# A change to a kernel

A Trainium2 kernel in raw Bass. Each change is traced through the code before it is run; then its result is given, and at the end why.

## The inputs

From the reference program:

~~~python
D_MODEL = 1024
BATCH = 1
SEQ = 512
DEPTH = 1
GRID_W = 64
CTX_LEN = 256
EPS = 1e-6
ROPE_BASE = 10000.0
RET_HEADS = 4
RET_DK = 128
RET_DV = 256
RET_CHUNK = 128
RET_QK_W = RET_HEADS * RET_DK
RET_V_W = RET_HEADS * RET_DV
DIFF_HEADS = 8
DIFF_D = 64
DIFF_QK_W = DIFF_HEADS * 2 * DIFF_D
DIFF_V_W = DIFF_HEADS * 2 * DIFF_D
Q_BLOCK = 128
IN_WIDTHS = (RET_QK_W, RET_QK_W, RET_V_W, RET_V_W, DIFF_QK_W, DIFF_QK_W, DIFF_V_W, D_MODEL, D_MODEL)
IN_COLS = 2 * RET_QK_W + 2 * RET_V_W + 2 * DIFF_QK_W + DIFF_V_W + 2 * D_MODEL
PEER_HEADS = 8
PEER_NKEYS = 128
PEER_EXPERTS = PEER_NKEYS * PEER_NKEYS
PEER_DKEY = 256
PEER_HALF = PEER_DKEY // 2
PEER_TOPK = 16
PEER_TOK_BLOCK = 128
kernel_name = 'hybrid_retention_diffattn_peer_dit_block'
_drawn_inputs = setup_inputs
def setup_inputs(seed: int = 0) -> dict:
    key = jax.random.key(seed)
    ks = jax.random.split(key, 23)
    f32 = jnp.float32
    def nrm(k, shape, s):
        return jax.random.normal(k, shape, f32) * s
    def gain(k, shape):
        return 1.0 + 0.05 * jax.random.normal(k, shape, f32)
    decay_base = -5.0 - jnp.arange(RET_HEADS, dtype=f32)
    return {
        'x': nrm(ks[0], (BATCH, SEQ, D_MODEL), 1.0),
        'c': nrm(ks[1], (BATCH, D_MODEL), 1.0),
        'ctx': nrm(ks[2], (BATCH, CTX_LEN, D_MODEL), 1.0),
        'c_ctx': nrm(ks[3], (D_MODEL,), 1.0),
        'w_mod': nrm(ks[4], (DEPTH, D_MODEL, 6 * D_MODEL), 0.5 * D_MODEL ** -0.5),
        'b_mod': nrm(ks[5], (DEPTH, 6 * D_MODEL), 0.02),
        'pre_mix_g': gain(ks[6], (DEPTH, D_MODEL)),
        'post_mix_g': gain(ks[7], (DEPTH, D_MODEL)),
        'pre_ffn_g': gain(ks[8], (DEPTH, D_MODEL)),
        'post_ffn_g': gain(ks[9], (DEPTH, D_MODEL)),
        'w_in': nrm(ks[10], (DEPTH, D_MODEL, IN_COLS), D_MODEL ** -0.5),
        'ret_decay_fwd': decay_base[None] + nrm(ks[11], (DEPTH, RET_HEADS), 0.1),
        'ret_decay_bwd': decay_base[None] + nrm(ks[12], (DEPTH, RET_HEADS), 0.1),
        'ret_gn_g': gain(ks[13], (DEPTH, RET_V_W)),
        'diff_lambda': nrm(ks[14], (DEPTH, 4, DIFF_D), 0.1),
        'diff_gn_g': gain(ks[15], (DEPTH, DIFF_V_W)),
        'w_br_ret': nrm(ks[16], (DEPTH, RET_V_W, D_MODEL), RET_V_W ** -0.5),
        'w_br_diff': nrm(ks[17], (DEPTH, DIFF_V_W, D_MODEL), DIFF_V_W ** -0.5),
        'w_out': nrm(ks[18], (DEPTH, D_MODEL, D_MODEL), D_MODEL ** -0.5),
        'peer_w_q': nrm(ks[19], (DEPTH, D_MODEL, PEER_HEADS * PEER_DKEY), D_MODEL ** -0.5),
        'peer_sub_keys': nrm(ks[20], (DEPTH, PEER_HEADS, 2, PEER_NKEYS, PEER_HALF), PEER_HALF ** -0.5),
        'peer_u': nrm(ks[21], (DEPTH, PEER_EXPERTS, D_MODEL), D_MODEL ** -0.5),
        'peer_v': nrm(ks[22], (DEPTH, PEER_EXPERTS, D_MODEL), D_MODEL ** -0.5),
    }
def setup_inputs(seed=0):
    import zlib
    import numpy as np
    out = dict(_drawn_inputs(seed))
    spreads = {}
    factors = {'post_ffn_g': 3.795}
    for name, (base, spread) in spreads.items():
        noise = np.random.default_rng([zlib.crc32(name.encode()), seed]).standard_normal(out[name].shape)
        drawn = base * np.exp(spread * noise) if base else spread * noise
        out[name] = jnp.asarray(drawn.astype(out[name].dtype))
    for name, factor in factors.items():
        out[name] = (out[name] * factor).astype(out[name].dtype)
    return out
~~~

## The kernel

This version passes the check below. Parts that the changes do not touch are left out, as marked.

~~~python
import math
from contextlib import ExitStack
import numpy as np
import concourse.bass as bass
from concourse import mybir
F32 = mybir.dt.float32
U32 = mybir.dt.uint32
ACT = mybir.ActivationFunctionType
ALU = mybir.AluOpType
AX = mybir.AxisListType
P = 128
D = 1024
KT = D // P
T = 512
TC = 256
TA = T + TC
NT = T // P
# ... lines 18 to 21 left out
RH, RDK, RDV = 4, 128, 256
DH, DD = 8, 64
# ... lines 24 to 29 left out
GR0 = DV0 + DH * 2 * DD
PH, PK, TOPK = 8, 128, 16
PDK = 256
USLOTS = VSLOTS = 8
NDIAG = 4
V_CREDIT = 32
LAG_W = (NT - 1) * P
M1W = 2 * NT * P - P
M2W = T + TC - P
WCOL = 896
ROPE_W = 384
# ... lines 41 to 44 left out
def shape_constants():
# ... lines 46 to 48 left out
    dist = np.concatenate([np.maximum(d1, 0), np.maximum(-d1, 0), d2 + TC, T - d2], axis=1)
# ... lines 50 to 58 left out
    rope = np.concatenate(table(RDK // 4) + table(DD // 4), axis=1)
    return small.astype(np.float32), dist.astype(np.float32), rope.astype(np.float32)
def build(nc, x, ctx, c_pair, w_mod, rows, w_in, decays, lam, w_br_ret, w_br_diff, w_out,
          w_q, keys, peer_u, peer_v, small, dist, rope, out, debug=None):
# ... lines 63 to 65 left out
    ps = es.enter_context(nc.psum_tensor("ps", [P, 8, 512], F32))
    wring = sb("wring", 2 * KT * WCOL)
    region_y = sb("region_ab", 2 * NT * D)
    region_o = sb("region_o", NT * D)
    region_z = sb("region_z", NT * D)
    region_u = sb("region_u", KT * TA)
    work = sb("work", 8 * D)
    tables = sb("tables", 2 * M1W + 3 * M2W + M1W)
    rope_t = sb("rope_t", NT * ROPE_W)
    small_t = sb("small_t", P + 16)
    vT = sb("vT", NROWS)
# ... lines 77 to 82 stand in the diff
    y_sb = region_y[:, 0:NT * D].rearrange("p (t n) -> p t n", t=NT)
    sg_sb = region_y[:, NT * D:].rearrange("p (t n) -> p t n", t=NT)
    onT = region_y[:, NT * D:].rearrange("p (k t) -> p k t", k=KT)
    x_in = region_y[:, 0:NTA * D].rearrange("p (t n) -> p t n", t=NTA)
    m_sb = y_sb
    x_again = sg_sb
    o_sb = region_o[:, :].rearrange("p (t n) -> p t n", t=NT)
    x1 = o_sb
    zT = region_z[:, :].rearrange("p (k t) -> p k t", k=KT)
    f_sb = region_z[:, :].rearrange("p (t n) -> p t n", t=NT)
    gate = work[:, :].rearrange("p (n t c) -> p n t c", n=4, t=NT)
    uslot = work[:, :].rearrange("p (s n) -> p s n", s=USLOTS)
    vslot = region_y[:, :].rearrange("p (s n) -> p s n", s=VSLOTS)
    d_pos, d_neg = tables[:, 0:M1W], tables[:, M1W:2 * M1W]
    c_fwd, c_bwd = tables[:, 2 * M1W:2 * M1W + M2W], tables[:, 2 * M1W + M2W:2 * M1W + 2 * M2W]
    mask1 = tables[:, 2 * M1W + 2 * M2W:3 * M1W + 2 * M2W]
    mask2 = tables[:, 3 * M1W + 2 * M2W:3 * M1W + 3 * M2W]
    row_gf, row_ga, row_af, row_bf = (tables[:, i * D:(i + 1) * D] for i in range(4))
# ... lines 101 to 126 left out
    csil = piece(stat, 2 * KT).rearrange("p (k j) -> p k j", j=2)
    eps_t = piece(stat, 1)
    ss, rms, rstd = piece(stat, 8), piece(stat, 8), piece(stat, 8)
    modv = piece(stat, 32).rearrange("p (k j) -> p k j", j=2)
    scaleA = piece(stat, 2 * KT).rearrange("p (k j) -> p k j", j=2)
# ... lines 132 to 136 left out
    colv = piece(stat, 4 * KT).rearrange("p (v k) -> p v k", v=4)
    ssq, rmsq, rq = (piece(stat, 2 * NT * DH) for _ in range(3))
    assert at[0] <= 672, at[0]
    rowsT = work[:, 0:P]
    lamb = work[:, P:P + 256]
# ... lines 142 to 148 stand in the diff
    top_f = piece(peer_t, 32).rearrange("p (a n) -> p a n", a=2)
    left = piece(peer_t, 256).rearrange("p (a n) -> p a n", a=2)
    cand = piece(peer_t, 256)
    cand2 = piece(peer_t, 256)
    fin_v = piece(peer_t, 16)
    pos = piece(peer_t, 16, U32)
    ab_i = piece(peer_t, 32, U32).rearrange("p (a n) -> p a n", a=2)
    ab_f = piece(peer_t, 32)
    hot = piece(peer_t, 512)
    ij = piece(peer_t, 32).rearrange("p (a n) -> p a n", a=2)
    idxs = piece(peer_t, NT * 16, U32).rearrange("p (t n) -> p t n", t=NT)
    logit = piece(peer_t, NT * 16).rearrange("p (t n) -> p t n", t=NT)
    dots = piece(peer_t, 32).rearrange("p (b n) -> p b n", b=2)
    gel = piece(peer_t, 32).rearrange("p (b n) -> p b n", b=2)
    soft = piece(peer_t, 32).rearrange("p (b n) -> p b n", b=2)
    ssum, sinv = piece(peer_t, 2), piece(peer_t, 2)
# ... lines 165 to 175 stand in the diff
    def s(name):
        if name not in made:
            made[name] = es.enter_context(nc.semaphore(name))
        return made[name]
    stood = {}
    def stand(eng, name):
        eng.sem_inc(s("stood_" + name), 1)
    w_in_v = w_in.rearrange("(k p) n -> p k n", p=P)
    w_mod_v = w_mod.rearrange("(p k) n -> p k n", k=KT)
    br_v = [w.rearrange("(k p) n -> p k n", p=P) for w in (w_br_ret, w_br_diff, w_out)]
    w_q_v = w_q.rearrange("(k p) n -> p k n", p=P)
# ... lines 187 to 189 left out
    C1 = 512
    block = es.enter_context(nc.Block())
    @block.sync
    def _(sp):
        def load(dst, src, name):
            return sp.dma_start(dst, src).then_inc(s(name), 16)
# ... lines 196 to 212 stand in the diff
        def diff_load(h, b):
            for j, base in enumerate((DQ0, DK0, DV0)):
# ... lines 215 to 222 stand in the diff
                ret_load(2 * i + b, b)
        for b in range(2):
            sp.wait_ge(s("r_proj"), 10 * (RH - 1 + b))
            diff_load(b, b)
        with sp.Fori(1, DH // 2) as i:
            for b in range(2):
                sp.wait_ge(s("diff_w_used"), 2 * i + b - 1)
                diff_load(2 * i + b, b)
        for n in range(4):
            b = n % 2
            if n < 2:
# ... lines 234 to 256 stand in the diff
            sp.wait_ge(s("y_ready"), t + 1)
            load(out_v[:, t, :], acc[:, t, :], "stored")
        sp.wait_ge(s("stored"), NT * 16)
    @block.tensor
    def _(pe):
        def product(out_ap, lhs, rhs, n=KT):
            for k in range(n):
# ... lines 264 to 276 stand in the diff
        for t in range(NTA):
            pe.wait_ge(s("xn_ready"), t + 1)
            if t >= 2:
                pe.wait_ge(s("ut_act"), t - 1)
                pe.wait_ge(s("ut_dve"), t - 1)
            for k in range(KT):
                last = pe.transpose(ps[:, 2 * (t % 2) + k // 4, (k % 4) * P:(k % 4 + 1) * P],
                                    x_in[:, t, k * P:(k + 1) * P], ident)
            last.then_inc(s("x_turned"), 1)
        pe.wait_ge(s("ut_act"), NTA)
        pe.wait_ge(s("ut_dve"), NTA)
        with pe.Fori(0, RH // 2) as i:
            for b in range(2):
                h = 2 * i + b
                def turn(t):
# ... lines 292 to 297 left out
                    pe.transpose(ps[:, 4 - t % 2, P:2 * P], rot[:, t % 2, P:2 * P], ident).then_inc(s("r_turned"), 1)
                for u in range(NTA + NT):
# ... lines 300 to 306 left out
                    product(ps[:, 6 + u % 2, 0:hi - lo], lambda k: uT[:, k, t * P:(t + 1) * P],
                            lambda k: W[b][:, k, lo:hi]).then_inc(s("r_proj"), 1)
# ... lines 309 to 321 left out
        def project(h, b, t):
            pe.wait_ge(s("d_tfree"), 6 * h + t + 1)
            lo = 0 if t < NT else P
            product(ps[:, 6 + t % 2, lo:3 * P], lambda k: uT[:, k, t * P:(t + 1) * P],
                    lambda k: W[b][:, k, lo:3 * P]).then_inc(s("d_proj"), 1)
        def turn_d(h, t):
            pe.wait_ge(s("d_took"), 6 * h + t + 1)
            pe.wait_ge(s("d_vcopied"), 6 * h + t + 1)
            for a in range(0 if t < NT else 1, 2):
                last = pe.transpose(ps[:, 6 + t % 2, a * P:(a + 1) * P], rot[:, t % 2, a * P:(a + 1) * P], ident)
            last.then_inc(s("d_turned"), 1)
# ... lines 333 to 345 left out
        def head(h, b, weights):
            for t in range(NT):
# ... lines 348 to 356 left out
                if weights is not None:
                    last = mod(h + 1, 1 - b, t)
                    if t == NT - 1:
                        last.then_inc(s("diff_w_used"), 1)
# ... lines 361 to 380 left out
        for j in range(4):
            last = mod(0, 0, j)
        last.then_inc(s("diff_w_used"), 1)
        turn_d(0, NTA - 1)
        first_scores(0, 0)
        with pe.Fori(0, DH // 2 - 1) as i:
            head(2 * i, 0, (s("diff_w_1"), 64 * i + 64))
# ... lines 388 to 400 stand in the diff
                if n >= 2:
                    pe.wait_ge(s("row_copied"), n - 1)
                for k in range(4):
                    pe.wait_ge(s("diag8"), 4 * n + k + 1)
                    pe.matmul(ps[:, 6 + n % 2, k * P:(k + 1) * P], ones[:, :], row_diag[:, k, :],
                              start=True, stop=True).then_inc(s("row_mm"), 1)
        for n in range(2 * NT):
            t, src = n % NT, (y_sb if n < NT else o_sb)
            pe.wait_ge(s("branch_normed"), n + 1)
            if n >= 2:
# ... lines 411 to 422 stand in the diff
            for b in range(2):
                pe.wait_ge(s(f"br_w_{b}"), 16 * n + 16)
                src = zT if b == 0 else onT
# ... lines 426 to 432 stand in the diff
                pe.wait_ge(s("m_copied"), t - 1)
            for k in range(KT):
                last = pe.transpose(ps[:, 2 * (t % 2) + k // 4, (k % 4) * P:(k % 4 + 1) * P], m_sb[:, t, k * P:(k + 1) * P], ident)
# ... lines 436 to 474 stand in the diff
            for e in range(TOPK):
                pe.wait_ge(s(f"v_in_{e % VSLOTS}"), 32 * n + 16 * (e // VSLOTS) + 16)
                pe.wait_ge(s("diag_ready"), TOPK * n + e + 1)
                for half in range(2):
                    last = pe.matmul(ps[:, 2 * (t % 2) + half, :], diag[:, e % NDIAG, :],
# ... lines 480 to 488 stand in the diff
                if t == 0:
                    pe.wait_ge(s("topk_done"), NT * h + NT)
                    queries(h + 1)
        for t in range(NT):
            weighted_sum(PH - 1, t)
    @block.scalar
    def _(act):
        def do(out_ap, in_ap, func=ACT.Copy, **kw):
            return act.activation(out_ap, in_ap, func, **kw)
        act.wait_ge(s("ld_c"), 16)
        do(csig, cin, ACT.Sigmoid).then_inc(s("csig"), 1)
# ... lines 500 to 507 left out
        do(rms[:, 0:NTA], ss[:, 0:NTA], ACT.Sqrt, scale=1.0 / D, bias=eps_t).then_inc(s("x_rms"), 1)
        act.wait_ge(s("ld_dec"), 16)
        do(dec_e, dec, ACT.Exp, scale=math.log(2.0)).then_inc(s("dec_e"), 1)
        act.wait_ge(s("lam_sums"), 1)
        do(lexp, lsum, ACT.Exp).then_inc(s("lam_exp"), 1)
        act.wait_ge(s("dec_y"), 1)
        do(dec_l, dec_y, ACT.Ln).then_inc(s("dec_ln"), 1)
        act.wait_ge(s("mod_ready"), 1)
        for t in range(NTA):
            act.wait_ge(s("x_turned"), t + 1)
            j = 0 if t < NT else 1
            for k in range(4):
                last = do(uT[:, k, t * P:(t + 1) * P], ps[:, 2 * (t % 2), k * P:(k + 1) * P], ACT.Identity,
                          scale=scaleA[:, k, j:j + 1], bias=modv[:, k, j:j + 1])
            last.then_inc(s("ut_act"), 1)
        act.sem_inc(s("r_tfree"), 2)
        act.sem_inc(s("r_yfree"), 2)
        act.wait_ge(s("ld_dist"), 16)
        act.wait_ge(s("dec_ready"), 1)
        with act.Fori(0, RH // 2) as i:
            for b in range(2):
                h = 2 * i + b
                act.wait_ge(s("r_dist"), h + 1)
                do(mask1, mask1, ACT.Exp).then_inc(s("r_mask"), 1)
                do(mask2, mask2, ACT.Exp).then_inc(s("r_mask"), 1)
                do(aT[:, 0:2, :].rearrange("p a n -> p (a n)")[:, 0:M2W],
                   aT[:, 0:2, :].rearrange("p a n -> p (a n)")[:, 0:M2W], ACT.Exp).then_inc(s("r_mask"), 1)
                def copy_t(t):
# ... lines 536 to 538 left out
                    last = do(kT[:, t * P:(t + 1) * P], ps[:, 4 - t % 2, P:2 * P])
                    last.then_inc(s("r_tfree"), 1)
                for u in range(NTA + NT):
                    act.wait_ge(s("r_proj"), 10 * h + u + 1)
                    if u < NTA:
                        act.wait_ge(s("r_took"), 10 * h + u + 3)
                        lo = 2 * RDK if u < NT else RDK
                        do(v_sb[:, u, :], ps[:, 6 + u % 2, lo:lo + RDV]).then_inc(s("r_vcopied"), 1)
                    else:
                        if u >= NTA + 2:
                            act.wait_ge(s("r_took"), 10 * h + u + 1)
                        do(eg[:, u % 2, :], ps[:, 6 + u % 2, 0:RDV], ACT.Exp, scale=-1.0).then_inc(s("r_eg"), 1)
                    if 1 <= u <= NTA:
                        copy_t(u - 1)
                for t in range(NT):
                    act.wait_ge(s("r_ystat"), NT * h + t + 1)
                    stand(act, "act")
                    do(y_sb[:, t, bass.ds(h * RDV, RDV)], ps[:, 3 + 2 * (t % 2), 0:RDV]).then_inc(s("r_yfree"), 1)
        act.sem_inc(s("d_tfree"), 2)
        act.sem_inc(s("d_exp"), 2)
        act.sem_inc(s("d_ofree"), 1)
        def copy_v(h, b, u):
            act.wait_ge(s("d_took"), 6 * h + u + 1)
            do(v_d[b][:, u, :], ps[:, 6 + u % 2, 2 * P:3 * P]).then_inc(s("d_vcopied"), 1)
        def copy_qk(h, b, t):
# ... lines 564 to 566 left out
            do(kTd[b][:, t * P:(t + 1) * P], ps[:, 6 + t % 2, P:2 * P]).then_inc(s("d_tfree"), 1)
# ... lines 568 to 573 left out
        def exps(h, t):
            for a in range(2):
                act.wait_ge(s("d_max"), 2 * (NT * h + t) + a + 1)
                table = ps[:, 2 * a:2 * a + 2, :].rearrange("p b n -> p (b n)")[:, 0:TA]
                do(prob[:, t % 2, a, :], table, ACT.Exp, scale=DD ** -0.5,
                   bias=nbias[:, 2 * (t % 2) + a:2 * (t % 2) + a + 1],
                   accum_out=rsum[:, 2 * (t % 2) + a:2 * (t % 2) + a + 1]).then_inc(s("d_exp"), 1)
        def head(h, b, ahead):
            exps(h, 0)
            for t in range(NT):
# ... lines 584 to 586 left out
                do(dT[:, :], ps[:, 4:6, :].rearrange("p b n -> p (b n)")[:, 0:TA]).then_inc(s("d_acopied"), 1)
                if t + 1 < NT:
                    exps(h, t + 1)
                elif ahead:
                    copy_qk(h + 1, 1 - b, NTA - 1)
                act.wait_ge(s("d_o"), NT * h + t + 1)
                stand(act, "act")
                do(o_sb[:, t, bass.ds(h * P, P)], ps[:, 5, 256:384], scale=rinv[:, 2 * (t % 2):2 * (t % 2) + 1])\
# ... lines 595 to 598 left out
        with act.Fori(0, DH // 2 - 1) as i:
            for b in range(2):
                head(2 * i + b, b, True)
        head(DH - 2, 0, True)
        head(DH - 1, 1, False)
        act.sem_inc(s("g_free"), 4)
# ... lines 605 to 647 stand in the diff
            do(gel[:, b, :], dots[:, b, :], ACT.Gelu)
            act.drain()
# ... lines 650 to 672 stand in the diff
        dve.memset(eps_t, EPS).then_inc(s("eps_set"), 1)
        dve.memset(ones[:, :], 1.0)
        dve.wait_ge(s("csig"), 1)
        tt(csil, cin.rearrange("p (k j) -> p k j", j=2), csig.rearrange("p (k j) -> p k j", j=2), ALU.mult)\
# ... lines 677 to 679 left out
        tt(lamp.rearrange("p (a n) -> p a n", a=2), lam4[:, :, 0, :], lam4[:, :, 1, :], ALU.mult)
        dve.drain()
        dve.tensor_reduce(lsum, lamp.rearrange("p (a n) -> p a n", a=2), AX.X, ALU.add).then_inc(s("lam_sums"), 1)
        dve.wait_ge(s("x_rms"), 1)
        dve.reciprocal(rstd[:, 0:NTA], rms[:, 0:NTA])
        dve.drain()
        for t in range(NTA):
            ts(x_in[:, t, :], x_in[:, t, :], rstd[:, t:t + 1], None, ALU.mult).then_inc(s("xn_ready"), 1)
        dve.wait_ge(s("dec_e"), 1)
        ts(dec_y, dec_e, -1.0, 1.0, ALU.mult, ALU.add).then_inc(s("dec_y"), 1)
# ... lines 690 to 699 left out
        tt(dec_l, dec_l, dec_r, ALU.mult).then_inc(s("dec_ready"), 1)
# ... lines 701 to 707 left out
        dve.wait_ge(s("mod1_used"), 4)
        tt(modv, modps[:, 0:16, :], vT[:, B_MOD:B_MOD + 16].unsqueeze(2).to_broadcast([P, 16, 2]), ALU.add)
        dve.drain()
        stt(scaleA, modv[:, 8:16, :], 1.0, vT[:, PRE_MIX:PRE_MIX + 8].unsqueeze(2).to_broadcast([P, 8, 2]),
            ALU.add, ALU.mult).then_inc(s("mod_ready"), 1)
        ts(vT[:, DIFF_GN:DIFF_GN + 8], vT[:, DIFF_GN:DIFF_GN + 8], 1.0 - LAM_INIT, None, ALU.mult)
        dve.drain()
        for t in range(NTA):
            dve.wait_ge(s("x_turned"), t + 1)
            j = 0 if t < NT else 1
            for k in range(4, KT):
                last = ts(uT[:, k, t * P:(t + 1) * P], ps[:, 2 * (t % 2) + 1, (k - 4) * P:(k - 3) * P],
                          scaleA[:, k, j:j + 1], modv[:, k, j:j + 1], ALU.mult, ALU.add)
            last.then_inc(s("ut_dve"), 1)
# ... lines 722 to 734 left out
        dve.sem_inc(s("r_took"), 2)
        dve.sem_inc(s("r_masked"), 3)
        dve.wait_ge(s("ld_rope"), 16)
        dve.wait_ge(s("ld_dist"), 16)
        with dve.Fori(0, RH // 2) as i:
            for b in range(2):
# ... lines 741 to 748 left out
                stt(mask1, d_pos, lf, mask1, ALU.mult, ALU.add).then_inc(s("r_dist"), 1)
                for u in range(NTA + NT):
                    t = u % NTA
                    bank = ps[:, 6 + u % 2, :]
                    if u < NTA:
                        dve.drain()
                        dve.wait_ge(s("r_proj"), 10 * h + u + 1)
                        if u < NT:
                            rotate(t, bank[:, 0:2 * RDK], 2, RDK // 4, 0).then_inc(s("r_took"), 1)
                        else:
                            cp(rot[:, t % 2, P:2 * P], bank[:, 0:P]).then_inc(s("r_took"), 1)
                    else:
# ... lines 761 to 766 left out
                        tt(sg_sb[:, t, bass.ds(h * RDV, RDV)], bank[:, 0:RDV], e, ALU.mult).then_inc(s("r_took"), 1)
# ... lines 768 to 770 left out
                for j in range(NTA):
# ... lines 772 to 774 left out
                    tt(aT[:, j, :], ps[:, j % 3, :], m, ALU.mult).then_inc(s("r_masked"), 1)
                for t in range(NT):
                    dve.wait_ge(s("r_y"), NT * h + t + 1)
                    stand(dve, "dve")
                    dve.bn_stats(bn6[:, bass.ds((h * NT + t) * 6, 6)], ps[:, 3 + 2 * (t % 2), 0:RDV]).then_inc(s("r_ystat"), 1)
        def take(h, t):
            bank = ps[:, 6 + t % 2, :]
            dve.drain()
            dve.wait_ge(s("d_proj"), 6 * h + t + 1)
            if t < NT:
                rotate(t, bank[:, 0:2 * P], 4, DD // 4, 256).then_inc(s("d_took"), 1)
            else:
                cp(rot[:, t % 2, P:2 * P], bank[:, P:2 * P]).then_inc(s("d_took"), 1)
# ... lines 788 to 791 left out
        def head_d(h, ahead):
            for t in range(NT):
                for a in range(2):
# ... lines 795 to 799 left out
                    ts(nbias[:, q:q + 1], rmx[:, q:q + 1], -(DD ** -0.5), None, ALU.mult).then_inc(s("d_max"), 1)
# ... lines 801 to 826 left out
        dve.sem_inc(s("q_sq"), 1)
# ... lines 828 to 840 left out
        for t in range(NT):
            y3 = y_sb[:, t, :].rearrange("p (h n) -> p h n", h=RH)
            tt(y3, y3, mv3[:, :, t, 0:1].to_broadcast([P, RH, RDV]), ALU.subtract)
            dve.drain()
            tt(y3, y3, rq_r[:, :, t:t + 1].to_broadcast([P, RH, RDV]), ALU.mult)
            dve.drain()
            tt(y_sb[:, t, :], y_sb[:, t, :], sg_sb[:, t, :], ALU.mult).then_inc(s("branch_normed"), 1)
        for t in range(NT):
            o3 = o_sb[:, t, :].rearrange("p (h n) -> p h n", h=DH)
            tt(o3, o3, rq[:, 16 + t * DH:16 + (t + 1) * DH].unsqueeze(2).to_broadcast([P, DH, P]), ALU.mult)\
                .then_inc(s("branch_normed"), 1)
        for n in range(32):
            if n >= 4:
                dve.wait_ge(s("row_mm"), n - 3)
            k = n % 4
            ts(row_diag[:, k, :], ident, colv[:, n // 8, n % 8:n % 8 + 1], None, ALU.mult).then_inc(s("diag8"), 1)
        dve.wait_ge(s("branch_normed"), 2 * NT)
# ... lines 858 to 864 stand in the diff
        dve.wait_ge(s("g_free"), 16 + 4)
        with dve.Fori(0, 2) as n:
            for b in range(2):
                for t in range(NT):
                    dve.wait_ge(s("br_proj"), 8 * n + 4 * b + t + 1)
                    g = gate[:, bass.ds(n + 2 * b, 1), t, :].rearrange("p o c -> p (o c)")
                    tt(g, ps[:, 4 * b + t, :], g, ALU.mult).then_inc(s("br_free"), 1)
                    if b == 1:
                        g0 = gate[:, bass.ds(n, 1), t, :].rearrange("p o c -> p (o c)")
                        dve.wait_ge(s("br_free"), 8 * n + 4 * b + t + 9)
# ... lines 875 to 884 stand in the diff
            stt(x1[:, t, :], x1[:, t, :], rstd[:, t:t + 1], row_ga, ALU.mult, ALU.mult)
            dve.drain()
            tt(x1[:, t, :], x1[:, t, :], x_again[:, t, :], ALU.add).then_inc(s("x1_ready"), 1)
            dve.wait_ge(s("x1_rms"), t + 1)
            dve.reciprocal(rstd[:, 4 + t:5 + t], rms[:, 4 + t:5 + t])
            dve.drain()
            stt(f_sb[:, t, :], x1[:, t, :], rstd[:, 4 + t:5 + t], row_af, ALU.mult, ALU.mult)
            dve.drain()
            tt(f_sb[:, t, :], f_sb[:, t, :], row_bf, ALU.add).then_inc(s("f_ready"), 1)
# ... lines 894 to 903 stand in the diff
            for a in range(2):
                dve.max(top_v[:, a, 0:8], sc[a])
            dve.drain()
            for a in range(2):
# ... lines 908 to 915 left out
            tt(cand.rearrange("p (i j) -> p i j", i=TOPK), top_v[:, 0, :].unsqueeze(2).to_broadcast([P, TOPK, TOPK]),
               top_v[:, 1, :].unsqueeze(1).to_broadcast([P, TOPK, TOPK]), ALU.add)
            dve.drain()
            dve.sem_inc(s("topk_done"), 1)
# ... lines 920 to 933 left out
            cp(ab_f, ab_i.rearrange("p a n -> p (a n)"))
            dve.drain()
            hot3 = hot.rearrange("p (m j) -> p m j", j=TOPK)
            hot4 = hot.rearrange("p (a m j) -> p a m j", a=2, j=TOPK)
            tt(hot3, ab_f.unsqueeze(2).to_broadcast([P, 32, TOPK]), iota16.unsqueeze(1).to_broadcast([P, 32, TOPK]), ALU.is_equal)
            dve.drain()
            tt(hot4, hot4, top_f.unsqueeze(2).to_broadcast([P, 2, TOPK, TOPK]), ALU.mult)
            dve.drain()
# ... lines 942 to 954 stand in the diff
            accumulate(t + 2)
            dve.wait_ge(s("gelu_done"), n + 1)
            dve.reciprocal(sinv[:, b:b + 1], ssum[:, b:b + 1])
            dve.drain()
            stt(wgt[:, b, :], gel[:, b, :], sinv[:, b:b + 1], soft[:, b, :], ALU.mult, ALU.mult).then_inc(s("w_ready"), 1)
# ... lines 960 to 989 stand in the diff
            for k in range(USLOTS):
                e = half * USLOTS + k
                pool.wait_ge(s(kind + "_used"), TOPK * n + e + 1 + need)
                stand(pool, "pool")
                pool.indirect_dma_start(out=dst[:, k, :], out_offset=None, in_=table,
                                        in_offset=bass.IndirectOffsetOnAxis(ap=idxs[:, t, e:e + 1], axis=0))\
                    .then_inc(s(f"{kind}_in_{k}"), 16)
        def u_rows(n, t, half):
            if half == 0:
                pool.wait_ge(s("idx_ready"), n + 1)
                stand(pool, "pool")
            rows_of(peer_u[:, :], uslot, n, t, half, "u", 0)
        def v_rows(n, t, half):
            rows_of(peer_v[:, :], vslot, n, t, half, "v", V_CREDIT - VSLOTS)
        for half in range(2):
# ... lines 1005 to 1017 left out
def kernel(**inputs):
# ... lines 1019 to 1022 left out
    small, dist, rope = shape_constants()
# ... lines 1024 to 1041 left out
~~~

## The check

Each version is built for the chip and then run in the instruction-level simulator with its race detector on. The run must end, and the outputs must be finite and agree with the reference within bounds. A version can fail by a data race, a semaphore race, a deadlock, NaN or inf, wrong values, a read of memory that it has not written, or a refusal by the build. The simulator fills memory that was never written with NaN and refuses most reads of bytes that still belong to an earlier tile.

## Change 1, to the kernel above

~~~diff
--- before.py
+++ after.py
@@ -77,6 +77,8 @@
     stat = sb("stat", 672)
     ones = sb("ones", P)
     W = [wring[:, i * KT * WCOL:(i + 1) * KT * WCOL].rearrange("p (k n) -> p k n", k=KT) for i in range(2)]
+    WC = [r[:, 0:KT * 512].rearrange("p (k n) -> p k n", k=KT)
+          for r in (wring[:, 0:KT * 512], wring[:, KT * WCOL:KT * (WCOL + 512)], region_z, region_u)]
     ident, iota16 = small_t[:, 0:P], small_t[:, P:P + 16]
     uT = region_u[:, :].rearrange("p (k t) -> p k t", k=KT)
     mT = fT = region_u[:, 0:KT * T].rearrange("p (k t) -> p k t", k=KT)
@@ -142,7 +144,8 @@
     lamp = work[:, P + 256:P + 384]
     row_diag = tables[:, 4 * D:4 * D + 512].rearrange("p (b n) -> p b n", b=4)
     square_u = region_y[:, NTA * D:].rearrange("p (b n) -> p b n", b=2)
-    peer_t = wring[:, 7680:10240]
+    beside = [wring[:, KT * 512:KT * WCOL], wring[:, KT * (WCOL + 512):]]
+    peer_t = beside[0][:, 0:2560]
     at[0] = 0
     top_v = piece(peer_t, 32).rearrange("p (a n) -> p a n", a=2)
     top_i = piece(peer_t, 32, U32).rearrange("p (a n) -> p a n", a=2)
@@ -165,11 +168,11 @@
     wgt = piece(peer_t, 32).rearrange("p (b n) -> p b n", b=2)
     diag = piece(peer_t, NDIAG * P).rearrange("p (b n) -> p b n", b=NDIAG)
     assert at[0] <= 2560, at[0]
-    wq_t = wring[:, 0:KT * PDK].rearrange("p (k n) -> p k n", k=KT)
-    keys_t = wring[:, 2048:2048 + 256].rearrange("p (a n) -> p a n", a=2)
-    keysT = wring[:, 2304:2304 + 256].rearrange("p (a n) -> p a n", a=2)
-    pqT = wring[:, 2560:2560 + 1024].rearrange("p (a n) -> p a n", a=2)
-    acc = wring[:, 3584:3584 + NT * D].rearrange("p (t n) -> p t n", t=NT)
+    keys_t = beside[0][:, 2560:2816].rearrange("p (a n) -> p a n", a=2)
+    keysT = beside[0][:, 2816:3072].rearrange("p (a n) -> p a n", a=2)
+    wq_t = beside[1][:, 0:KT * PDK].rearrange("p (k n) -> p k n", k=KT)
+    pqT = beside[1][:, KT * PDK:KT * PDK + 1024].rearrange("p (a n) -> p a n", a=2)
+    acc = wring[:, 0:NT * D].rearrange("p (t n) -> p t n", t=NT)
     square_b = rope_t[:, 0:D]
     modps = ps[:, 5, 416:512].rearrange("p (c j) -> p c j", j=2)
     made = {}
@@ -196,17 +199,12 @@
         load(cin, c_pair.rearrange("(p k) j -> p (k j)", k=KT), "ld_c")
         load(small_t[:, :], small, "ld_small")
         load(rowsT[0:NROWS, :], rows, "ld_rows")
-        for b in range(2):
-            load(W[b][:, :, 0:C1], w_mod_v[:, :, b * C1:(b + 1) * C1], f"w_mod1_{b}")
         load(x_in[:, 0:NT, :], x_v, "ld_x")
         load(x_in[:, NT:NTA, :], ctx_v, "ld_ctx")
         load(dec, decays.partition_broadcast(P), "ld_dec")
         load(lamb, lam.partition_broadcast(P), "ld_lam")
-        for b in range(2):
-            sp.wait_ge(s("mod1_used"), b + 1)
-            load(W[b][:, :, 0:C1], w_mod_v[:, :, (2 + b) * C1:(3 + b) * C1], f"w_mod1_{b}")
-        load(rope_t[:, :].rearrange("p (t n) -> p t n", t=NT), rope.rearrange("(t p) n -> p t n", p=P), "ld_rope")
-        load(tables[:, 0:2 * M1W + 2 * M2W], dist, "ld_dist")
+        for n in range(4):
+            load(WC[n], w_mod_v[:, :, n * C1:(n + 1) * C1], f"w_mod1_{n}")
         def ret_load(h, b):
             for dst, base, width in ((0, RQ0, RDK), (RDK, RK0, RDK), (2 * RDK, RV0, RDV), (2 * RDK + RDV, RG0, RDV)):
                 load(W[b][:, :, dst:dst + width], w_in_v[:, :, bass.ds(h * width + base, width)], f"ret_w_{b}")
@@ -215,8 +213,11 @@
                 load(W[b][:, :, j * P:(j + 1) * P], w_in_v[:, :, bass.ds(h * P + base, P)], f"diff_w_{b}")
             load(W[b][:, :, 3 * P:3 * P + C1], w_mod_v[:, :, bass.ds(h * C1 + 4 * C1, C1)], f"diff_w_{b}")
         for b in range(2):
-            sp.wait_ge(s("mod1_used"), 3 + b)
+            sp.wait_ge(s("mod1_used"), 1 + b)
             ret_load(b, b)
+            if b == 0:
+                load(rope_t[:, :].rearrange("p (t n) -> p t n", t=NT), rope.rearrange("(t p) n -> p t n", p=P), "ld_rope")
+                load(tables[:, 0:2 * M1W + 2 * M2W], dist, "ld_dist")
         with sp.Fori(1, RH // 2) as i:
             for b in range(2):
                 sp.wait_ge(s("r_proj"), 20 * i + 10 * b - 10)
@@ -234,23 +235,22 @@
                 sp.wait_ge(s("diff_w_used"), DH - 1 + b)
             else:
                 sp.wait_ge(s("g_proj"), 4 * (b + 1))
-            load(W[b][:, :, 0:C1], w_in_v[:, :, n * C1 + GR0:(n + 1) * C1 + GR0], f"gate_w_{b}")
+            load(WC[b], w_in_v[:, :, n * C1 + GR0:(n + 1) * C1 + GR0], f"gate_w_{b}")
+        load(wq_t, w_q_v[:, :, 0:PDK], "ld_wq")
+        load(keys_t, keys[0].rearrange("a k d -> k a d"), "ld_wq")
         for n in range(2):
             for b in range(2):
                 if n == 0:
                     sp.wait_ge(s("g_proj"), 4 * (3 + b))
                 else:
                     sp.wait_ge(s("br_proj"), 4 * (b + 1))
-                load(W[b][:, :, 0:C1], br_v[b][:, :, n * C1:(n + 1) * C1], f"br_w_{b}")
+                load(WC[b], br_v[b][:, :, n * C1:(n + 1) * C1], f"br_w_{b}")
         for b in range(2):
             sp.wait_ge(s("br_proj"), 8 + 4 * (b + 1))
-            load(W[b][:, :, 0:C1], br_v[2][:, :, b * C1:(b + 1) * C1], f"out_w_{b}")
+            load(WC[b], br_v[2][:, :, b * C1:(b + 1) * C1], f"out_w_{b}")
         load(x_again, x_v, "ld_x2")
-        sp.wait_ge(s("mix"), 2 * NT)
-        load(wq_t, w_q_v[:, :, 0:PDK], "ld_wq")
-        load(keys_t, keys[0].rearrange("a k d -> k a d"), "ld_wq")
         with sp.Fori(0, PH - 1) as h:
-            sp.wait_ge(s("q_proj"), 2 * h + 2)
+            sp.wait_ge(s("q_proj"), 2 * h + 2 * NT)
             load(wq_t, w_q_v[:, :, bass.ds(h * PDK + PDK, PDK)], "ld_wq")
             load(keys_t, keys[bass.ds(h + 1, 1)].rearrange("o a k d -> k (o a) d"), "ld_wq")
         for t in range(NT):
@@ -264,13 +264,11 @@
                 last = pe.matmul(out_ap, lhs(k), rhs(k), start=(k == 0), stop=(k == n - 1))
             return last
         pe.wait_ge(s("csil_ready"), 1)
-        with pe.Fori(0, 2) as i:
-            for b in range(2):
-                pe.wait_ge(s(f"w_mod1_{b}"), 16 * i + 16)
-                for j in range(4):
-                    last = product(modps[:, bass.ds((2 * i + b) * 4 + j, 1), :].rearrange("p c j -> p (c j)"),
-                                   lambda k: W[b][:, k, j * P:(j + 1) * P], lambda k: csil[:, k, :])
-                last.then_inc(s("mod1_used"), 1)
+        for n in range(4):
+            pe.wait_ge(s(f"w_mod1_{n}"), 16)
+            for j in range(4):
+                last = product(modps[:, n * 4 + j, :], lambda k: WC[n][:, k, j * P:(j + 1) * P], lambda k: csil[:, k, :])
+            last.then_inc(s("mod1_used"), 1)
         pe.wait_ge(s("ld_rows"), 16)
         pe.wait_ge(s("ld_small"), 16)
         pe.transpose(ps[:, 4, 0:NROWS], rowsT[0:NROWS, :], small_t[0:NROWS, 0:NROWS]).then_inc(s("rows_turned"), 1)
@@ -388,13 +386,15 @@
             head(2 * i + 1, 1, (s("diff_w_0"), 64 * i + 128))
         head(DH - 2, 0, (s("diff_w_1"), 32 * DH))
         head(DH - 1, 1, None)
-        with pe.Fori(0, 2) as i:
-            for b in range(2):
-                pe.wait_ge(s(f"gate_w_{b}"), 16 * i + 16)
-                for t in range(NT):
-                    pe.wait_ge(s("g_free"), 4 * (2 * i + b) + t + 1)
-                    last = product(ps[:, t, :], lambda k: uT[:, k, t * P:(t + 1) * P], lambda k: W[b][:, k, 0:C1])
-                    last.then_inc(s("g_proj"), 1)
+        def gate_chunk(n):
+            b = n % 2
+            pe.wait_ge(s(f"gate_w_{b}"), 16 * (n // 2) + 16)
+            for t in range(NT):
+                pe.wait_ge(s("g_free"), 4 * n + t + 1)
+                product(ps[:, t, :], lambda k: uT[:, k, t * P:(t + 1) * P], lambda k: WC[b][:, k, :])\
+                    .then_inc(s("g_proj"), 1)
+        for n in range(3):
+            gate_chunk(n)
         for v in range(4):
             for half in range(2):
                 n = 2 * v + half
@@ -411,12 +411,11 @@
                 pe.wait_ge(s("branch_copied"), n - 1)
             elif n == 1:
                 pe.wait_ge(s("row_copied"), 8)
-            if n == 0:
-                pe.wait_ge(s("g_free"), 16 + 2)
-            bank = 6 * (n % 2)
             for k in range(KT):
-                last = pe.transpose(ps[:, bank + k // 4, (k % 4) * P:(k % 4 + 1) * P], src[:, t, k * P:(k + 1) * P], ident)
+                last = pe.transpose(ps[:, 4 + 2 * (n % 2) + k // 4, (k % 4) * P:(k % 4 + 1) * P],
+                                    src[:, t, k * P:(k + 1) * P], ident)
             last.then_inc(s("branch_turned"), 1)
+        gate_chunk(3)
         pe.wait_ge(s("branch_copied"), 2 * NT)
         pe.wait_ge(s("g_free"), 16 + 4)
         with pe.Fori(0, 2) as n:
@@ -426,7 +425,7 @@
                 for t in range(NT):
                     pe.wait_ge(s("br_free"), 8 * n + 4 * b + t + 1)
                     product(ps[:, 4 * b + t, :], lambda k: src[:, k, t * P:(t + 1) * P],
-                            lambda k: W[b][:, k, 0:C1]).then_inc(s("br_proj"), 1)
+                            lambda k: WC[b][:, k, :]).then_inc(s("br_proj"), 1)
         for t in range(NT):
             pe.wait_ge(s("m_ready"), NT + t + 1)
             if t >= 2:
@@ -436,39 +435,54 @@
             last.then_inc(s("m_turned"), 1)
         for b in range(2):
             pe.wait_ge(s(f"out_w_{b}"), 16)
-        def turn_f(t):
+        def keys_of(h, bank):
+            pe.wait_ge(s("ld_wq"), 32 * h + 32)
+            for a in range(2):
+                last = pe.transpose(ps[:, bank, a * P:(a + 1) * P], keys_t[:, a, :], ident)
+            last.then_inc(s("keys_turned"), 1)
+        def queries_of_tile(t):
             pe.wait_ge(s("f_ready"), t + 1)
-            if t >= 2:
-                pe.wait_ge(s("f_copied"), t - 1)
             for k in range(KT):
-                last = pe.transpose(ps[:, 2 * (t % 2) + k // 4, (k % 4) * P:(k % 4 + 1) * P], f_sb[:, t, k * P:(k + 1) * P], ident)
+                last = pe.transpose(ps[:, k // 4, (k % 4) * P:(k % 4 + 1) * P], f_sb[:, t, k * P:(k + 1) * P], ident)
             last.then_inc(s("f_turned"), 1)
+            pe.wait_ge(s("f_copied"), t + 1)
+            if t == 0:
+                pe.wait_ge(s("keys_copied"), 1)
+            for a in range(2):
+                product(ps[:, 2 + a, 0:P], lambda k: wq_t[:, k, a * P:(a + 1) * P],
+                        lambda k: fT[:, k, t * P:(t + 1) * P]).then_inc(s("q_proj"), 1)
+            if t in (1, 2):
+                pe.wait_ge(s("topk_done"), t)
+            for a in range(2):
+                pe.wait_ge(s("q_copied"), 2 * t + a + 1)
+                last = pe.matmul(ps[:, 6 + a, t * P:(t + 1) * P], pqT[:, a, t * P:(t + 1) * P], keysT[:, a, :],
+                                 start=True, stop=True)
+            last.then_inc(s("scored"), 1)
+        keys_of(0, 6)
         for t in range(NT):
             pe.wait_ge(s("m_copied"), t + 1)
-            if t >= 2:
-                pe.wait_ge(s("mix_out"), 2 * (t - 1))
             for n in range(2):
-                product(ps[:, 4 + 2 * (t % 2) + n, :], lambda k: mT[:, k, t * P:(t + 1) * P],
-                        lambda k: W[n][:, k, 0:C1]).then_inc(s("mix"), 1)
-        for t in range(NT):
-            turn_f(t)
+                if t >= 1:
+                    pe.wait_ge(s("mix_out"), 2 * (t - 1) + n + 1)
+                product(ps[:, 4 + n, :], lambda k: mT[:, k, t * P:(t + 1) * P],
+                        lambda k: WC[n][:, k, :]).then_inc(s("mix"), 1)
+            if t >= 1:
+                queries_of_tile(t - 1)
+        queries_of_tile(NT - 1)
         def queries(h):
-            pe.wait_ge(s("ld_wq"), 32 * h + 32)
-            for a in range(2):
-                last = pe.transpose(ps[:, 4, a * P:(a + 1) * P], keys_t[:, a, :], ident)
-            last.then_inc(s("keys_turned"), 1)
+            keys_of(h, 4)
             for a in range(2):
                 if a == 1:
-                    pe.wait_ge(s("q_copied"), 2 * h + 1)
+                    pe.wait_ge(s("q_copied"), 2 * (h + NT - 1) + 1)
                 product(ps[:, 5, :], lambda k: wq_t[:, k, a * P:(a + 1) * P], lambda k: fT[:, k, :]).then_inc(s("q_proj"), 1)
             for a in range(2):
-                pe.wait_ge(s("q_copied"), 2 * h + a + 1)
+                pe.wait_ge(s("q_copied"), 2 * (h + NT - 1) + a + 1)
                 if a == 0:
                     pe.wait_ge(s("keys_copied"), h + 1)
                 for t in range(NT):
                     last = pe.matmul(ps[:, 6 + a, t * P:(t + 1) * P], pqT[:, a, t * P:(t + 1) * P], keysT[:, a, :],
                                      start=True, stop=True)
-                last.then_inc(s("scored"), 1)
+            last.then_inc(s("scored"), 1)
         def weighted_sum(h, t):
             n = NT * h + t
             pe.wait_ge(s("acc_added"), n + 1)
@@ -480,9 +494,8 @@
                                      vslot[:, e % VSLOTS, half * 512:(half + 1) * 512],
                                      start=(e == 0), stop=(e == TOPK - 1))
                 last.then_inc(s("v_used"), 1)
+        pe.wait_ge(s("mix_out"), 2 * NT)
         pe.sem_inc(s("v_used"), V_CREDIT)
-        pe.wait_ge(s("f_copied"), NT)
-        queries(0)
         with pe.Fori(0, PH - 1) as h:
             for t in range(NT):
                 weighted_sum(h, t)
@@ -605,43 +618,59 @@
         act.wait_ge(s("q_sq"), 1)
         do(rmsq[:, 0:16], mv.rearrange("p (n j) -> p n j", j=2)[:, :, 1], ACT.Sqrt, bias=eps_t).then_inc(s("br_rms"), 1)
         do(rmsq[:, 16:48], ssq[:, 16:48], ACT.Sqrt, scale=1.0 / P, bias=eps_t).then_inc(s("br_rms"), 1)
-        with act.Fori(0, 2) as i:
-            for b in range(2):
-                for t in range(NT):
-                    act.wait_ge(s("g_proj"), 4 * (2 * i + b) + t + 1)
-                    stand(act, "act")
-                    do(gate[:, bass.ds(2 * i + b, 1), t, :].rearrange("p o c -> p (o c)"), ps[:, t, :], ACT.Sigmoid)\
-                        .then_inc(s("g_free"), 1)
+        def sigmoids(n):
+            for t in range(NT):
+                act.wait_ge(s("g_proj"), 4 * n + t + 1)
+                do(gate[:, n, t, :], ps[:, t, :], ACT.Sigmoid).then_inc(s("g_free"), 1)
+        for n in range(3):
+            sigmoids(n)
         for n in range(8):
             act.wait_ge(s("row_mm"), 4 * n + 4)
             dst = (row_gf, row_ga, row_af, row_bf)[n // 2]
             do(dst[:, (n % 2) * 512:(n % 2 + 1) * 512], ps[:, 6 + n % 2, :]).then_inc(s("row_copied"), 1)
+        sigmoids(3)
         for t in range(NT):
             act.wait_ge(s("m_turned"), t + 1)
             do(mT[:, :, t * P:(t + 1) * P], ps[:, 2 * (t % 2):2 * (t % 2) + 2, :].rearrange("p b (k n) -> p (b k) n", n=P))\
                 .then_inc(s("m_copied"), 1)
-        for t in range(NT):
-            act.wait_ge(s("mix_out"), 2 * t + 2)
-            if t:
-                act.drain()
+        act.wait_ge(s("keys_turned"), 1)
+        do(keysT, ps[:, 6, 0:256].rearrange("p (a n) -> p a n", a=2)).then_inc(s("keys_copied"), 1)
+        def copy_tile(t):
+            act.wait_ge(s("f_turned"), t + 1)
+            do(fT[:, :, t * P:(t + 1) * P], ps[:, 0:2, :].rearrange("p b (k n) -> p (b k) n", n=P)).then_inc(s("f_copied"), 1)
+            for a in range(2):
+                act.wait_ge(s("q_proj"), 2 * t + a + 1)
+                do(pqT[:, a, t * P:(t + 1) * P], ps[:, 2 + a, 0:P]).then_inc(s("q_copied"), 1)
+        for t in range(NT):
+            for n in range(2):
+                act.wait_ge(s("mix"), 2 * t + n + 1)
+                do(x1[:, t, n * 512:(n + 1) * 512], ps[:, 4 + n, :]).then_inc(s("mix_out"), 1)
+            act.drain()
             do(square_b, x1[:, t, :], ACT.Square, accum_out=ss[:, t:t + 1])
             act.drain()
             do(rms[:, t:t + 1], ss[:, t:t + 1], ACT.Sqrt, scale=1.0 / D, bias=eps_t).then_inc(s("mix_rms"), 1)
+            if 1 <= t < NT - 1:
+                copy_tile(t - 1)
+                act.drain()
             act.wait_ge(s("x1_ready"), t + 1)
             do(square_b, x1[:, t, :], ACT.Square, accum_out=ss[:, 4 + t:5 + t])
             act.drain()
             do(rms[:, 4 + t:5 + t], ss[:, 4 + t:5 + t], ACT.Sqrt, scale=1.0 / D, bias=eps_t).then_inc(s("x1_rms"), 1)
-        for t in range(NT):
-            act.wait_ge(s("f_turned"), t + 1)
-            do(fT[:, :, t * P:(t + 1) * P], ps[:, 2 * (t % 2):2 * (t % 2) + 2, :].rearrange("p b (k n) -> p (b k) n", n=P))\
-                .then_inc(s("f_copied"), 1)
+        copy_tile(NT - 2)
+        copy_tile(NT - 1)
         def copies(h):
             act.wait_ge(s("keys_turned"), h + 1)
             do(keysT, ps[:, 4, 0:256].rearrange("p (a n) -> p a n", a=2)).then_inc(s("keys_copied"), 1)
             for a in range(2):
-                act.wait_ge(s("q_proj"), 2 * h + a + 1)
+                act.wait_ge(s("q_proj"), 2 * (h + NT - 1) + a + 1)
                 do(pqT[:, a, :], ps[:, 5, :]).then_inc(s("q_copied"), 1)
-        def unit(h, t):
+        def square_sum(t):
+            act.wait_ge(s("acc_added"), NT * PH - 1 + t)
+            act.drain()
+            do(square_b, acc[:, t, :], ACT.Square, accum_out=ss[:, t:t + 1])
+            act.drain()
+            do(rms[:, t:t + 1], ss[:, t:t + 1], ACT.Sqrt, scale=1.0 / D, bias=eps_t).then_inc(s("y_rms"), 1)
+        def unit(h, t, last=False):
             n, b = NT * h + t, t % 2
             act.wait_ge(s("u_used"), TOPK * n + TOPK + USLOTS)
             do(soft[:, b, :], logit[:, t, :], ACT.Exp, accum_out=ssum[:, b:b + 1])
@@ -650,23 +679,20 @@
             act.sem_inc(s("gelu_done"), 1)
             act.wait_ge(s("w_ready"), n + 1)
             for e in range(TOPK):
+                if last and e == USLOTS:
+                    square_sum(0)
+                    square_sum(1)
                 act.wait_ge(s("v_used"), TOPK * n + e + 1 - NDIAG + V_CREDIT)
                 do(diag[:, e % NDIAG, :], ident, scale=wgt[:, b, e:e + 1]).then_inc(s("diag_ready"), 1)
-        copies(0)
         with act.Fori(0, PH - 1) as h:
             for t in range(NT):
                 unit(h, t)
                 if t == 0:
                     copies(h + 1)
         for t in range(NT):
-            unit(PH - 1, t)
-        for t in range(NT):
-            act.wait_ge(s("acc_final"), t + 1)
-            if t >= 1:
-                act.drain()
-            do(square_b, acc[:, t, :], ACT.Square, accum_out=ss[:, t:t + 1])
-            act.drain()
-            do(rms[:, t:t + 1], ss[:, t:t + 1], ACT.Sqrt, scale=1.0 / D, bias=eps_t).then_inc(s("y_rms"), 1)
+            unit(PH - 1, t, last=(t == NT - 1))
+        square_sum(2)
+        square_sum(3)
     @block.vector
     def _(dve):
         tt, ts, stt, cp = dve.tensor_tensor, dve.tensor_scalar, dve.scalar_tensor_tensor, dve.tensor_copy
@@ -858,7 +884,7 @@
         for n in range(2 * NT):
             t, dst, gain = n % NT, (zT if n < NT else onT), (RET_GN if n < NT else DIFF_GN)
             dve.wait_ge(s("branch_turned"), n + 1)
-            bank = 6 * (n % 2)
+            bank = 4 + 2 * (n % 2)
             tt(dst[:, :, t * P:(t + 1) * P], ps[:, bank:bank + 2, :].rearrange("p b (k n) -> p (b k) n", n=P),
                vT[:, gain:gain + 8].unsqueeze(2).to_broadcast([P, KT, P]), ALU.mult).then_inc(s("branch_copied"), 1)
         dve.sem_inc(s("br_free"), 8)
@@ -875,10 +901,7 @@
                         tt(m_sb[:, t, bass.ds(n * 512, 512)], g0, g, ALU.add).then_inc(s("m_ready"), 1)
         dve.wait_ge(s("row_copied"), 8)
         dve.wait_ge(s("ld_x2"), 16)
-        for t in range(NT):
-            for n in range(2):
-                dve.wait_ge(s("mix"), 2 * t + n + 1)
-                cp(x1[:, t, n * 512:(n + 1) * 512], ps[:, 4 + 2 * (t % 2) + n, :]).then_inc(s("mix_out"), 1)
+        def residual(t):
             dve.wait_ge(s("mix_rms"), t + 1)
             dve.reciprocal(rstd[:, t:t + 1], rms[:, t:t + 1])
             dve.drain()
@@ -894,10 +917,13 @@
         def topk(h, t, first=False):
             m = NT * h + t
             dve.drain()
-            if t == 0:
-                for a in range(2):
-                    dve.wait_ge(s("scored"), 2 * h + a + 1)
-            if not first:
+            if first:
+                dve.wait_ge(s("scored"), t + 1)
+            else:
+                if t == 0:
+                    dve.wait_ge(s("scored"), h + NT)
+                elif t == 2:
+                    dve.wait_ge(s("scored"), NT)
                 dve.wait_ge(s("v_used"), TOPK * (m - 3) + V_CREDIT)
             stand(dve, "dve")
             sc = [ps[:, 6 + a, t * P:(t + 1) * P] for a in range(2)]
@@ -942,13 +968,17 @@
             dve.tensor_reduce(ij.rearrange("p a n -> p (a n)"), hot3, AX.X, ALU.add)
             dve.drain()
             stt(idxs[:, t, :], ij[:, 0, :], float(PK), ij[:, 1, :], ALU.mult, ALU.add).then_inc(s("idx_ready"), 1)
-        def unit(h, t, ahead=True):
+        def dot_products(h, t, half):
             n, b = NT * h + t, t % 2
             dve.drain()
-            for e in range(TOPK):
+            for e in range(half * USLOTS, (half + 1) * USLOTS):
                 dve.wait_ge(s(f"u_in_{e % USLOTS}"), 32 * n + 16 * (e // USLOTS) + 16)
                 dve.tensor_tensor_reduce(uslot[:, e % USLOTS, :], uslot[:, e % USLOTS, :], f_sb[:, t, :], 1.0, 0.0,
                                          ALU.mult, ALU.add, dots[:, b, e:e + 1]).then_inc(s("u_used"), 1)
+        def unit(h, t, ahead=True, halves=(0, 1)):
+            n, b = NT * h + t, t % 2
+            for half in halves:
+                dot_products(h, t, half)
             if ahead:
                 topk(h + (t + 2) // NT, (t + 2) % NT)
             dve.wait_ge(s("v_used"), TOPK * (n - 1) + V_CREDIT)
@@ -960,30 +990,38 @@
         def accumulate(t):
             a3 = acc[:, t % NT, :].rearrange("p (b n) -> p b n", b=2)
             return tt(a3, a3, ps[:, 2 * (t % 2):2 * (t % 2) + 2, :], ALU.add).then_inc(s("acc_added"), 1)
+        dve.drain()
         dve.sem_inc(s("u_used"), USLOTS)
-        dve.wait_ge(s("mix"), 2 * NT)
-        dve.memset(wring[:, 3584:3584 + NT * D], 0.0)
-        dve.wait_ge(s("f_copied"), NT)
+        residual(0)
+        residual(1)
+        topk(0, 0, first=True)
+        residual(2)
+        topk(0, 1, first=True)
+        dot_products(0, 0, 0)
+        residual(3)
+        dve.memset(acc, 0.0)
+        dve.wait_ge(s("q_copied"), 2 * NT)
         dve.memset(ps[:, 0:4, :], 0.0)
-        topk(0, 0, first=True)
-        topk(0, 1, first=True)
-        with dve.Fori(0, PH - 1) as h:
+        for t in range(NT):
+            unit(0, t, halves=(0, 1) if t else (1,))
+        with dve.Fori(1, PH - 1) as h:
             for t in range(NT):
                 unit(h, t)
+        def finish(t):
+            dve.wait_ge(s("y_rms"), t + 1)
+            dve.reciprocal(rstd[:, t:t + 1], rms[:, t:t + 1])
+            dve.drain()
+            stt(acc[:, t, :], acc[:, t, :], rstd[:, t:t + 1], row_gf, ALU.mult, ALU.mult)
+            dve.drain()
+            tt(acc[:, t, :], acc[:, t, :], x1[:, t, :], ALU.add).then_inc(s("y_ready"), 1)
         for t in range(NT):
             unit(PH - 1, t, ahead=t < 2)
+        finish(0)
+        finish(1)
         for t in range(2):
             dve.wait_ge(s("v_used"), TOPK * (NT * PH - 1 + t) + V_CREDIT)
             accumulate(t + 2)
-        dve.drain()
-        dve.sem_inc(s("acc_final"), NT)
-        for t in range(NT):
-            dve.wait_ge(s("y_rms"), t + 1)
-            dve.reciprocal(rstd[:, t:t + 1], rms[:, t:t + 1])
-            dve.drain()
-            stt(acc[:, t, :], acc[:, t, :], rstd[:, t:t + 1], row_gf, ALU.mult, ALU.mult)
-            dve.drain()
-            tt(acc[:, t, :], acc[:, t, :], x1[:, t, :], ALU.add).then_inc(s("y_ready"), 1)
+            finish(t + 2)
     @block.gpsimd
     def _(pool):
         def rows_of(table, dst, n, t, half, kind, need):
~~~

### Trace

1. The hunks in order.
- Views: `WC[0]`=wring 0:4096, `WC[1]`=wring 7168:11264, `WC[2]`=region_z, `WC[3]`=region_u.
- `peer_t`=wring 4096:6656, `keys_t` 6656:6912, `keysT` 6912:7168, `wq_t` 11264:13312, `pqT` 13312:14336, `acc` 0:4096.
- SP: four w_mod loads on `w_mod1_0..3`; rope and dist after the first `ret_load`; gate, branch and out loads into `WC`; first `ld_wq` load earlier; new `q_proj` threshold.
- PE: unrolled modulation, three gate chunks, rows, transposes in banks 4-7, chunk 3; per-tile `queries_of_tile` between the mixes; `scored` once per head.
- ACT: static sigmoids, `mix_out` copies, `copy_tile`, early `square_sum`.
- DVE: `residual`, split `dot_products`, peeled head 0, `finish`; `acc_final` gone.

2. Space. wring has 2·8·896=14336 columns. beside[0] is 4096:7168, beside[1] is 11264:14336. 2560+256+256=3072 and 2048+1024=3072. All disjoint from `WC[0]` and `WC[1]`; only `acc` shares `WC[0]`. region_z holds 4096 columns and region_u 6144, so both 4096-column views fit.

3. Start. Can region_u be overwritten while `WC[3]` is read? uT is first written by ACT after `mod_ready`, and by DVE after `mod1_used` 4. Both follow the fourth chunk. `ret_load(0,0)` fills wring 0:7168 after `mod1_used` 1, when only `WC[0]` lay there; W[1] waits for 2. Chunks 2 and 3 lie elsewhere. Early tenants of region_z stand in lines left out; the printed ones (zT, f_sb) come far later. No cycle: the w_mod loads are issued before SP's first wait, so dist and rope arrive after `mod1_used` 1, and both engines wait for `ld_dist`.

4. Gates. SP n=0,1 wait `diff_w_used` 7 and 8, as before, when the old load also replaced live columns of W[b]. n=2,3 wait `g_proj` 4 and 8, so WC[b] is free. `gate_chunk(3)` waits `gate_w_1` 32 and `g_free` 13..16, which are sigmoids of chunk 2 plus the credit of 4. ACT does three chunks, eight row copies, then chunk 3; PE does three, rows, transposes, chunk 3. DVE issues branch norms, 32 diagonals, then copies. Every wait points backwards. `br_w` loads wait `g_proj` 12 and 16. The removed `stand` calls stood before dynamically addressed copies; those are now static and nothing printed waits on them.

5. Bank 5 holds `modps` in columns 416:512. Does transpose n=0, now in banks 4 and 5, erase modulation values still needed? k=4..7 fill bank 5 columns 0:512, so yes it erases them. However PE first issues row matmuls waiting `diag8` up to 32, and each diagonal is built from `colv`, the four remaining modulation vectors. So DVE's conversion from `modps` precedes. The diff-head reads of banks 4 and 5 precede too, through `br_rms` and `branch_normed` 1. n=1 waits `row_copied` 8 for banks 6 and 7; n>=2 waits `branch_copied` n-1. DVE reads the matching `4 + 2 * (n % 2)`.

6. Early `ld_wq`. wring 11264:14336 is W[1]'s tail, used by head 7's weights; SP has passed `diff_w_used` 8. `keys_t` is in W[0]. Both DMAs share a semaphore, but PE waits for the full 32, consistent with the Trainium skill's page "DMA: Bandwidth & Descriptors", where partial counts prove nothing. The next load waits `q_proj` 8, past all four tiles; SP h=6 waits 20=8+2·6.

7. Interleave, first trip. PE waits `m_copied` 1 and mixes into banks 4,5. ACT copies, squares, gives `mix_rms` 1; `residual(0)` gives `x1_ready` 1, ACT `x1_rms` 1, DVE `f_ready` 1. Trip t=1: PE waits `mix_out` 1,2, mixes, then `queries_of_tile(0)`. Does it write banks 0-3 before ACT has copied m tiles 2 and 3, having waited only `m_copied` 2? `f_ready` 1 comes through `x1_rms` 1, which ACT issues after all four m copies with drains between. Closed. ACT meanwhile reaches `copy_tile(0)`, which supplies `f_copied` 1 and `q_copied` 1,2; scoring into bank 6 waits `keys_copied` 1 first.

8. mT and fT are the same bytes. Can fT tile t-1 replace unread mT? Mix t-1 was issued before the transpose whose `f_turned` ACT awaits. The Trainium skill's tensor-engine page says matmuls complete in program order, so that read is over.

9. Middle trip. ACT t=2: `mix_rms` 3, `copy_tile(1)`. PE tile 1 waits `topk_done` 1 before touching banks 6,7; DVE's `topk(0,0)` has `scored` 1 and waits for nothing later. `residual(2)` follows, then `topk(0,1)` on `scored` 2. Tile 2 waits `topk_done` 2. Tile 3 has no such wait: is DVE reading those banks? Its next read is `topk(0,2)`, which waits `scored` 4. No collision.

10. Last trip. ACT t=3 waits `x1_ready` 4 before `copy_tile(2)`. DVE must pass `topk(0,1)` and `dot_products(0,0,0)`. The latter needs the first eight u gathers: `idx_ready` 1 from `topk(0,0)`, and `u_used` 1..8 from the credit of 8 issued after a drain. The initial pool order is partly left out, but the printed `u_rows` needs nothing from `v`. `residual(3)` then yields `f_ready` 4; PE waits in tile 2 on `f_copied` 3, which ACT gives after `x1_rms` 4. No cycle. uslot occupies the gate bytes, already consumed by DVE before that drain.

11. vslot covers m_sb and x_again. Credit 32 is issued after `queries_of_tile(3)` waited `f_ready` 4, following the last residual add; `v_rows` needs at least 25, so it cannot start early. `memset(acc)` over WC[0] follows `mix_rms` 4, hence `mix` 8. The PSUM memset follows `q_copied` 8, the last ACT read of banks 0-3. A drain in `dot_products` separates both memsets from `accumulate`.

12. Heads. Counts for h=1: `q_proj` 9,10, `q_copied` 9,10, `keys_turned` 2, `keys_copied` 2, `scored` 5=h+NT. `queries(1)` waits `topk_done` 4, so banks 6,7 are unread. Banks 4,5 are free by `mix_out` 8. The peeled `unit(0,0)` runs half 1 only, its half 0 already in `dots` buffer 0; Fori(1,7) and the last head complete eight.

13. Tail. Unit n accumulates tile (n+2)%4. Tile 0 is final at unit 30, `acc_added` 31; tile 1 at 32; then 33 and 34. `square_sum(t)` waits 31+t, matching. At e==8 ACT needs 32, which DVE gave before `w_ready` 32. DVE's `finish(0)` and `finish(1)` wait `y_rms` 1,2; ACT's remaining eight diagonals depend only on PE `v_used`, and PE weighted sum 31 needs `acc_added` 32. `finish(2)` waits `y_rms` 3 after `acc_added` 33. Good.

14. No fault emerges. The riskiest new access is the transpose into bank 5 over `modps`, closed by `pe.wait_ge(s("diag8"), 4 * n + k + 1)`; next is scoring beside top-k, closed by `pe.wait_ge(s("topk_done"), t)`. Doubt remains over region_z's early tenants and the left-out pool lines. The forecast is a pass.

Verdict before the run: it passes the check (chance of passing: 85 in 100).

### Result

The version passed the check.

## Why change 1 passed

A near version deadlocked:

~~~text
DeadlockException: Deadlock detected!
simulate(): machine quiescent with 17 timeline(s) still parked — deadlock:
  core 0 I-178: parked on SemWait { wait: SyncWait { sync_type: semaphore, id: 122, ant_name: Some("g_proj"), wait_mode: sem_ge_imm, wait_value: Some(16), wait_reg: None }, receive_overhead_ns: 0 }
  core 0 I-1971: parked on SemWait { wait: SyncWait { sync_type: semaphore, id: 162, ant_name: Some("row_copied"), wait_mode: sem_ge_imm, wait_value: Some(1), wait_reg: None }, receive_overhead_ns: 12 }
[cut]
~~~

From that version to this one:

~~~diff
--- before.py
+++ after.py
@@ -619,15 +619,15 @@
         do(rmsq[:, 0:16], mv.rearrange("p (n j) -> p n j", j=2)[:, :, 1], ACT.Sqrt, bias=eps_t).then_inc(s("br_rms"), 1)
         do(rmsq[:, 16:48], ssq[:, 16:48], ACT.Sqrt, scale=1.0 / P, bias=eps_t).then_inc(s("br_rms"), 1)
-        with act.Fori(0, 2) as i:
-            for b in range(2):
-                for t in range(NT):
-                    act.wait_ge(s("g_proj"), 4 * (2 * i + b) + t + 1)
-                    stand(act, "act")
-                    do(gate[:, bass.ds(2 * i + b, 1), t, :].rearrange("p o c -> p (o c)"), ps[:, t, :], ACT.Sigmoid)\
-                        .then_inc(s("g_free"), 1)
+        def sigmoids(n):
+            for t in range(NT):
+                act.wait_ge(s("g_proj"), 4 * n + t + 1)
+                do(gate[:, n, t, :], ps[:, t, :], ACT.Sigmoid).then_inc(s("g_free"), 1)
+        for n in range(3):
+            sigmoids(n)
         for n in range(8):
             act.wait_ge(s("row_mm"), 4 * n + 4)
             dst = (row_gf, row_ga, row_af, row_bf)[n // 2]
             do(dst[:, (n % 2) * 512:(n % 2 + 1) * 512], ps[:, 6 + n % 2, :]).then_inc(s("row_copied"), 1)
+        sigmoids(3)
         for t in range(NT):
             act.wait_ge(s("m_turned"), t + 1)
~~~

The easiest place to break is the join of gate chunks and row broadcasts. PE runs `for n in range(3): gate_chunk(n)`, raising `g_proj` to 12. It then starts the eight half-row broadcasts, four matmuls each, and for n=2 waits `row_copied` 1. Chunk 3, which gives 13 to 16, comes only later. ACT must therefore copy rows before it waits for 13. The line that keeps this right is `sigmoids(3)` standing after the row copies.

In the near version ACT ran the old loop over all four chunks first. At its last chunk it needed `g_proj` 13, while PE stood at `row_copied` 1: neither could move. The printed I-1971, waiting for `row_copied` 1, is likely PE. I-178, waiting for `g_proj` 16, is likely SP's `br_w` load, a victim of the stall; ACT's own wait falls in the cut part or is not named. In the kernel before the change both engines finished four chunks before the rows, so the same ACT loop was safe.

The deciding rule comes from the code: each engine takes its waits in program order, so two engines must not each put the signal that the other awaits behind its own wait for the other's signal, as `row_copied` 1 and `g_proj` 13 stood in the near version. The Trainium skill's hang page lists unsatisfiable waits as a cause.

On a chip. No chip run of this version is shown, and a pass in the simulator leaves that open.

The trace in hindsight. The forecast was right. Step 4 decided it: "ACT does three chunks, eight row copies, then chunk 3; PE does three, rows, transposes, chunk 3", though it does not write out the `row_copied` 1 against `g_proj` 13 cycle. Step 3 is false in "`ret_load(0,0)` fills wring 0:7168": the four widths are 128+128+256+256, so it writes 768 of every 896 columns. The ordering argument is unaffected. Step 1's "`scored` once per head" holds only for heads 1 to 7: for head 0 `queries_of_tile` raises it once per tile, as steps 9 and 12 count it. Step 5 on `colv`, step 3 on the early tenants of region_z and step 10 on the pool order rest on left-out lines; the pass settles those doubts for the simulator only.

To carry over. When one engine's block is split so that part of it moves behind another exchange, check that the consuming engine's loop is split at the same point, by following both engines' waits in program order.
